# A change to a kernel

A Trainium2 kernel in raw Bass. Each change is traced through the code before it is run; then its result is given, and at the end why.

## The inputs

From the reference program:

~~~python
D_MODEL = 1024
BATCH = 1
SEQ = 256
DEPTH = 2
EPS = 1e-6
D_MIX = D_MODEL
LRU_WIDTH = D_MIX // 2
LRU_BLOCKS = 8
LRU_BLOCK_W = LRU_WIDTH // LRU_BLOCKS
LRU_C = 8.0
CONV_W = 4
N_HEADS = 8
QK_NOPE = 64
QK_ROPE = 32
V_HEAD = 64
Q_LORA = 256
KV_LORA = 128
ROPE_THETA = 10000.0
Q_BLOCK = 128
IN_SPLITS = (LRU_WIDTH, 2 * LRU_WIDTH, 2 * LRU_WIDTH + Q_LORA,
             2 * LRU_WIDTH + Q_LORA + KV_LORA)
IN_COLS = 2 * LRU_WIDTH + Q_LORA + KV_LORA + QK_ROPE
D_FF_DENSE = 2816
N_EXPERTS = 8
TOP_K = 2
D_FF_EXPERT = 1792
N_DENSE = (DEPTH + 1) // 2
N_MOE = DEPTH // 2
kernel_name = "hymba_rglru_mla_moe_trunk"
_drawn_inputs = setup_inputs
def setup_inputs(seed: int = 0) -> dict:
    key = jax.random.key(seed)
    ks = jax.random.split(key, 32)
    f32 = jnp.float32
    def nrm(k, shape, fan_in):
        return jax.random.normal(k, shape, f32) * (fan_in ** -0.5)
    def gain(k, shape):
        return 1.0 + 0.02 * jax.random.normal(k, shape, f32)
    def bias(k, shape):
        return 0.02 * jax.random.normal(k, shape, f32)
    u = jax.random.uniform(ks[10], (DEPTH, LRU_WIDTH), f32, minval=0.9, maxval=0.999)
    a0 = u ** (1.0 / LRU_C)
    lru_lambda = jnp.log(a0) - jnp.log1p(-a0)
    return {
        "x": jax.random.normal(ks[0], (BATCH, SEQ, D_MODEL), f32),
        "positions": jnp.broadcast_to(jnp.arange(SEQ, dtype=jnp.int32), (BATCH, SEQ)),
        "norm_mix": gain(ks[1], (DEPTH, D_MODEL)),
        "w_in": nrm(ks[2], (DEPTH, D_MODEL, IN_COLS), D_MODEL),
        "conv_w": nrm(ks[3], (DEPTH, CONV_W, LRU_WIDTH), CONV_W),
        "conv_b": bias(ks[4], (DEPTH, LRU_WIDTH)),
        "lru_wa": nrm(ks[5], (DEPTH, LRU_BLOCKS, LRU_BLOCK_W, LRU_BLOCK_W), LRU_BLOCK_W),
        "lru_ba": bias(ks[6], (DEPTH, LRU_BLOCKS, LRU_BLOCK_W)),
        "lru_wx": nrm(ks[7], (DEPTH, LRU_BLOCKS, LRU_BLOCK_W, LRU_BLOCK_W), LRU_BLOCK_W),
        "lru_bx": bias(ks[8], (DEPTH, LRU_BLOCKS, LRU_BLOCK_W)),
        "lru_lambda": lru_lambda,
        "q_norm": gain(ks[11], (DEPTH, Q_LORA)),
        "w_uq": nrm(ks[12], (DEPTH, Q_LORA, N_HEADS * (QK_NOPE + QK_ROPE)), Q_LORA),
        "kv_norm": gain(ks[13], (DEPTH, KV_LORA)),
        "w_ukv": nrm(ks[14], (DEPTH, KV_LORA, N_HEADS * (QK_NOPE + V_HEAD)), KV_LORA),
        "w_out": nrm(ks[15], (DEPTH, D_MIX, D_MODEL), D_MIX),
        "norm_ffn": gain(ks[16], (DEPTH, D_MODEL)),
        "dense_w_gate": nrm(ks[17], (N_DENSE, D_MODEL, D_FF_DENSE), D_MODEL),
        "dense_w_up": nrm(ks[18], (N_DENSE, D_MODEL, D_FF_DENSE), D_MODEL),
        "dense_w_down": nrm(ks[19], (N_DENSE, D_FF_DENSE, D_MODEL), D_FF_DENSE),
        "router_w": nrm(ks[20], (N_MOE, D_MODEL, N_EXPERTS), D_MODEL),
        "expert_w_gate": nrm(ks[21], (N_MOE, N_EXPERTS, D_MODEL, D_FF_EXPERT), D_MODEL),
        "expert_w_up": nrm(ks[22], (N_MOE, N_EXPERTS, D_MODEL, D_FF_EXPERT), D_MODEL),
        "expert_w_down": nrm(ks[23], (N_MOE, N_EXPERTS, D_FF_EXPERT, D_MODEL), D_FF_EXPERT),
        "norm_final": gain(ks[24], (D_MODEL,)),
    }
def setup_inputs(seed=0):
    import zlib
    import numpy as np
    out = dict(_drawn_inputs(seed))
    spreads = {}
    factors = {'lru_ba': 21.452, 'lru_bx': 8.0, 'q_norm': 5.045, 'kv_norm': 3.364, 'norm_final': 8.116}
    for name, (base, spread) in spreads.items():
        noise = np.random.default_rng([zlib.crc32(name.encode()), seed]).standard_normal(out[name].shape)
        drawn = base * np.exp(spread * noise) if base else spread * noise
        out[name] = __import__('jax').numpy.asarray(drawn.astype(out[name].dtype))
    for name, factor in factors.items():
        out[name] = (out[name] * factor).astype(out[name].dtype)
    return out
~~~

## The kernel

This version passes the check below. Parts that the changes do not touch are left out, as marked.

~~~python
import math
from contextlib import ExitStack
import numpy as np
import concourse.bass as bass
from concourse import mybir
P = 128
BF16 = mybir.dt.bfloat16
F32, F32R, I32, U32 = mybir.dt.float32, mybir.dt.float32r, mybir.dt.int32, mybir.dt.uint32
ALU = mybir.AluOpType
ACT = mybir.ActivationFunctionType
AX = mybir.AxisListType.X
EPS = 1e-6
# ... lines 13 to 16 left out
HALF = QK_ROPE // 2
ROPE_THETA = 10000.0
TOP_K = 2
LRU_C = 8.0
# ... lines 21 to 24 left out
MASKED = -1e30
def trunk(nc, x, positions, norm_mix, w_in, conv_w, conv_b, lru_wa, lru_ba, lru_wx, lru_bx,
          lru_lambda, q_norm, w_uq, kv_norm, w_ukv, w_out, norm_ffn, dense_w_gate, dense_w_up,
          dense_w_down, router_w, expert_w_gate, expert_w_up, expert_w_down, norm_final, out):
    DEPTH, D, IN_COLS = w_in.shape
    SEQ = x.shape[1]
    NB = SEQ // P
    KT = D // P
    LW = conv_w.shape[2]
    LT = LW // P
# ... lines 35 to 37 left out
    E = expert_w_gate.shape[1]
# ... lines 39 to 41 left out
    MORE = (NB * P * TOP_K) // (P + 1)
    JOBS = E + MORE
# ... lines 44 to 63 left out
    with ctx:
        def sb(name, shape, dt=F32):
            return ctx.enter_context(nc.sbuf_tensor(name, shape, dt))
        def sem(name):
            return ctx.enter_context(nc.semaphore(name))
# ... lines 69 to 71 left out
        xs = sb("xs", [P, NB, D])
        xn = sb("xn", [P, NB, D])
# ... lines 74 to 99 left out
        ident = sb("ident", [P, P])
        mask = sb("mask", [P, 3 * P])
        rows = yg[0:102, 3, 0:P]
        prm = sb("prm", [P, 102])
        lru_c = sb("lru_c", [P, 4, DEPTH * LT])
        pos_i = sb("pos_i", [P, NB], I32)
        pos_f = sb("pos_f", [P, NB])
# ... lines 107 to 109 left out
        trig_in = yg[:, 2, 0:2 * NB * HALF].rearrange("p (w b n) -> p w b n", w=2, b=NB)
        trig = sb("trig", [P, 2, NB, HALF])
        ssq = sb("ssq", [P, NB])
        mean = sb("mean", [P, NB])
        rstd = sb("rstd", [P, NB])
# ... lines 115 to 122 left out
        grow = xc[:, :, :].rearrange("p t n -> p (t n)")
# ... lines 124 to 126 left out
        def over(name, shape, dt=F32R):
            at = (expert_at[0] + 31) // 32 * 32
            expert_at[0] = at + (2 if dt == BF16 else 4) * int(np.prod(shape[1:]))
# ... lines 130 to 145 stand in the diff
        rw = gg[:, 3, 0:KT * E]
        rw_hi, rw_lo = (w[:, 0, 1, 0:KT * E] for w in (sm_hi, sm_lo))
        lg, top, topi, topf = (gg[:, 2, 16 * k:16 * k + 16].rearrange("p (b e) -> p b e", b=NB) for k in range(4))
# ... lines 149 to 151 left out
        gates, place = (gg[:, 3, 80 + NB * JOBS * k:80 + NB * JOBS * (k + 1)].rearrange("p (b e) -> p b e", b=NB) for k in range(2))
        i8 = sb("i8", [P, E])
        dif = sb("dif", [P, NB])
# ... lines 155 to 157 left out
        jobs = sb("jobs", [1, 4], I32)
        bank = [ctx.enter_context(nc.psum_tensor(f"bank{i}", [P, 512], F32)) for i in range(8)]
        landed = [sem(f"landed{i}") for i in range(RAW)]
        hi_made, lo_made = sem("hi_made"), sem("lo_made")
        used = sem("used")
        x_in, rows_in, pos_in, rw_in, wout_s = sem("x_in"), sem("rows_in"), sem("pos_in"), sem("rw_in"), sem("stored")
        bd_in, grow_in = sem("bd_in"), sem("grow_in")
        bd_zero, consts = sem("bd_zero"), sem("consts")
        prm_t, prm_r = sem("prm_t"), sem("prm_r")
        lam_e, lru_r = sem("lam_e"), sem("lru_r")
        angle_r, trig_r = sem("angle_r"), sem("trig_r")
        ss_r, rstd_r, xn_a, xn_v = sem("ss_r"), sem("rstd_r"), sem("xn_a"), sem("xn_v")
        nT, nT_hi, nT_lo = sem("nT"), sem("nT_hi"), sem("nT_lo")
        xl_r, yg_r = sem("xl_r"), sem("yg_r")
        zss_r, zrstd_r, cn_r, kr_r, kr_c = sem("zss_r"), sem("zrstd_r"), sem("cn_r"), sem("kr_r"), sem("kr_c")
        cT, cT_hi, cT_lo = sem("cT"), sem("cT_hi"), sem("cT_lo")
        q_c, q_r, k_a, k_v = sem("q_c"), sem("q_r"), sem("k_a"), sem("k_v")
        xc_r, gate_p, gate_t = sem("xc_r"), sem("gate_p"), sem("gate_t")
        decay_r, a_r = sem("decay_r"), sem("a_r")
        sq_r, gin_r, gth_r, gg_r, iw_r = sem("sq_r"), sem("gin_r"), sem("gth_r"), sem("gg_r"), sem("iw_r")
        lru_o, lru_hi, lru_lo = sem("lru_o"), sem("lru_hi"), sem("lru_lo")
        qkT_p, qkT_r, s_p, s_r, p_r, pn_r, pT_p, pT_r, o_p, o_hi, o_lo = (
            sem("qkT_p"), sem("qkT_r"), sem("s_p"), sem("s_r"), sem("p_r"), sem("pn_r"), sem("pT_p"),
            sem("pT_r"), sem("o_p"), sem("o_hi"), sem("o_lo"))
        mix_r, first_rows = sem("mix_r"), sem("first_rows")
        gu_p, sg_r, hid_r, hT_p, hT_hi, hT_lo = (
            sem("gu_p"), sem("sg_r"), sem("hid_r"), sem("hT_p"), sem("hT_hi"), sem("hT_lo"))
        y_r = sem("y_r")
# ... lines 186 to 194 stand in the diff
            n = [0]
            def step(*ins):
                n[0] += 1
                ins[-1].then_inc(s, 1)
                eng.wait_ge(s, n[0])
# ... lines 200 to 283 left out
        def act_unit_ops(act, nb, u0, gu_done):
# ... lines 285 to 292 left out
            def turned(s):
                for b in range(nb):
                    act.wait_ge(hT_p, u0 + nb * s + b + 1)
                    o = b if nb == 2 else s % 2
                    act.activation(sm_hi[:, s % SLOTS, b, :], bank[6 + o][:, 0:FW], ACT.Copy).then_inc(hT_hi, 1)
            return finish, turned
        def vec_unit_ops(dve, nb, u0):
# ... lines 300 to 304 left out
            def turned(s):
                for b in range(nb):
                    dve.wait_ge(hT_hi, u0 + nb * s + b + 1)
                    o = b if nb == 2 else s % 2
                    dve.tensor_tensor(sm_lo[:, s % SLOTS, b, :], bank[6 + o][:, 0:FW],
                                      sm_hi[:, s % SLOTS, b, :].bitcast(F32), ALU.subtract).then_inc(hT_lo, 1)
            return finish, turned
        block = ctx.enter_context(nc.Block())
        @block.sync
        def _(sp):
            for b in range(NB):
                sp.dma_start(xs[:, b, :], x[0, b * P:(b + 1) * P, :]).then_inc(x_in, 16)
            r0 = 0
            for v in (norm_mix.rearrange("l (k p) -> (l k) p", p=P),
                      norm_ffn.rearrange("l (k p) -> (l k) p", p=P),
                      conv_w.rearrange("l j (t p) -> (l j t) p", p=P),
                      conv_b.rearrange("l (t p) -> (l t) p", p=P),
# ... lines 322 to 326 left out
                sp.dma_start(rows[r0:r0 + v.shape[0], :], v).then_inc(rows_in, 16)
                r0 += v.shape[0]
            sp.dma_start(pos_i[:, :], positions.rearrange("o (b p) -> p (o b)", p=P),
                         allow_slow_non_contiguous=True).then_inc(pos_in, 16)
            def load_mix(l):
                first = FIRST["mix", l]
                for c, (wd, k, src) in enumerate(mix_sources(l)):
                    if first + c >= RAW:
                        sp.wait_ge(lo_made, first + c - RAW + 1)
                    s = raw_slot(first, c)
                    dst = raw[:, s, 0:k * wd].rearrange("p (k n) -> p k n", k=k)
                    for j in range(2):
                        ks, ns = ((slice(j * k // 2, (j + 1) * k // 2), slice(0, wd)) if k > 1 else
                                  (slice(0, 1), slice(j * wd // 2, (j + 1) * wd // 2)))
                        sp.dma_start(dst[:, ks, ns], src[:, ks, ns]).then_inc(landed[s], 16)
# ... lines 342 to 346 left out
            sp.wait_ge(bd_zero, 1)
            load_gates(0)
            load_mix(0)
            sp.wait_ge(gate_p, 1)
# ... lines 351 to 358 left out
            sp.wait_ge(jobs_r, 1)
            last = sp.value_load(jobs[0:1, 0:1], min_val=E - 1, max_val=E - 1 + MORE)
# ... lines 361 to 364 left out
            for b in range(NB):
                sp.wait_ge(out_r, b + 1)
                sp.dma_start(out[0, b * P:(b + 1) * P, :], xn[:, b, :]).then_inc(wout_s, 16)
            sp.wait_ge(wout_s, 16 * NB)
        @block.gpsimd
        def _(pool):
# ... lines 371 to 377 left out
            pool.affine_select(out=ident[:], in_=ident[:], compare_op=ALU.not_equal, fill=1.0, base=0,
                               pattern=[[-1, P]], channel_multiplier=1)
            step(pool.memset(mask[:], 0.0))
            for c in (0, 2 * P):
                pool.affine_select(out=mask[:, c:c + P], in_=mask[:, c:c + P], compare_op=ALU.is_ge,
                                   fill=MASKED, base=0, pattern=[[-1, P]], channel_multiplier=1)
            pool.iota(i8[:], pattern=[[1, E]], base=0, channel_multiplier=0,
                      allow_small_or_imprecise_dtypes=True).then_inc(consts, 1)
            def rms(k):
                for b in range(NB):
                    pool.wait_ge(ss_r, NB * k + b + 1)
                    step(pool.tensor_scalar(mean[:, b:b + 1], ssq[:, b:b + 1], 1.0 / D, EPS, ALU.mult, ALU.add))
                    pool.tensor_tensor(rstd[:, b:b + 1], mean[:, b:b + 1], mhalf[:, 0:1], ALU.pow).then_inc(rstd_r, 1)
            for l in range(DEPTH):
                rms(2 * l)
                pool.wait_ge(zss_r, l + 1)
                for w, n in enumerate((QL, KVL)):
                    ins = pool.tensor_scalar(zmean[:, w, :], zssq[:, w, :], 1.0 / n, EPS, ALU.mult, ALU.add)
# ... lines 396 to 399 left out
                step(pool.tensor_scalar(gg[:], gg[:], 0.044715, 1.0, ALU.mult, ALU.add))
# ... lines 401 to 406 left out
                step(pool.tensor_scalar(gg[:], gg[:], 1.0, 1.0, ALU.mult, ALU.add))
                pool.tensor_tensor(gg[:], gg[:], yg[:], ALU.mult).then_inc(gg_r, 1)
                pool.wait_ge(gate_t, l + 1)
# ... lines 410 to 431 stand in the diff
        def _(act):
            step = stepper(act, a_ch)
            def hi(first, c, width=CHUNK, i=0):
                act.wait_ge(landed[raw_slot(first, c)], 32 * raw_turn(first, c, i))
                if isinstance(i, int) and i == 0 and first + c < SPLIT:
                    pass
                else:
# ... lines 439 to 448 stand in the diff
                for j in range(4):
                    act.wait_ge(nT, 4 * k + j + 1)
                    for t in range(2):
                        kt = 2 * j + t
# ... lines 453 to 464 stand in the diff
                    hi(first, 0, 4 * ZT)
                    hi(first, 1, 4 * ZT)
                    norm(2 * l, y_r, 1)
# ... lines 468 to 475 stand in the diff
                for b in range(NB):
                    act.activation(cn[:, b, 0:QL], bank[b][:, 0:QL], ACT.Square, accum_out=zssq[:, 0, b:b + 1])
# ... lines 478 to 481 left out
                for j in range(2):
                    ins = act.activation(xl[:, 2 * j:2 * j + 2, CONV_W - 1:],
                                         bank[4 + j][:].rearrange("p (t n) -> p t n", t=2), ACT.Copy)
                ins.then_inc(xl_r, 1)
                act.wait_ge(cT, l + 1)
                for t in range(CT):
                    g = 96 + 2 * l + t if t < QL // P else 100 + l
                    ins = act.activation(c_hi[:, t, :], bank[2 + t // 2][:, (t % 2) * SEQ:(t % 2 + 1) * SEQ], ACT.Copy,
                                         scale=prm[:, g:g + 1])
# ... lines 491 to 501 left out
                act.wait_ge(lru_r, 1)
                for t in range(LT):
                    c = l * LT + t
                    act.activation(ta[:, t, :], bank[t // 2][:, (t % 2) * SEQ:(t % 2 + 1) * SEQ], ACT.Tanh,
                                   scale=0.5, bias=lru_c[:, 1, c:c + 1])
                    ins = act.activation(tb[:, t, :], bank[2 + t // 2][:, (t % 2) * SEQ:(t % 2 + 1) * SEQ], ACT.Tanh,
                                         scale=0.5, bias=lru_c[:, 2, c:c + 1])
# ... lines 509 to 515 left out
                def decay():
                    act.wait_ge(gate_t, l + 1)
                    for t in range(LT):
                        c = l * LT + t
                        ins = act.activation(tr[:, t, :], ta[:, t, :], ACT.Tanh, scale=lru_c[:, 0, c:c + 1],
                                             bias=lru_c[:, 0, c:c + 1])
                    ins.then_inc(decay_r, 1)
                def gelu_and_root():
                    act.wait_ge(gin_r, l + 1)
                    act.activation(gg[:], gg[:], ACT.Tanh, scale=math.sqrt(2.0 / math.pi)).then_inc(gth_r, 1)
                    act.wait_ge(decay_r, l + 1)
                    act.activation(ts[:], tr[:], ACT.Sqrt, scale=-1.0).then_inc(sq_r, 1)
                def recurrence():
                    for t in range(LT):
                        c = l * LT + t
                        ins = act.activation(ta[:, t, :], ta[:, t, :], ACT.Exp, scale=lru_c[:, 3, c:c + 1],
                                             bias=lru_c[:, 3, c:c + 1])
                    ins.then_inc(a_r, 1)
                def qk_turn(h):
# ... lines 535 to 538 left out
                    act.activation(qkT[:, h % 2, :], bank[h % 2][0:QK, :], ACT.Copy).then_inc(qkT_r, 1)
                def exps(h):
                    n = N_HEADS * l + h
                    act.wait_ge(s_r, n + 1)
                    for j, (c0, c1) in enumerate(((0, P), (P, 3 * P))):
                        ins = act.activation(pr[:, h % 2, c0:c1], pr[:, h % 2, c0:c1], ACT.Exp, scale=SCALE,
                                             bias=nmx[:, h % 2, j:j + 1], accum_out=rs[:, h % 2, j:j + 1])
                    ins.then_inc(p_r, 1)
                def p_turn(h):
# ... lines 548 to 551 left out
                    act.activation(pT[:, h % 2, :], bank[4 + h % 2][:, 0:3 * P], ACT.Copy).then_inc(pT_r, 1)
                def o_split(g):
                    act.wait_ge(o_p, N_HEADS * l + 4 * g + 4)
                    act.activation(act_hi[:, LT + 2 * g:LT + 2 * g + 2, :],
                                   bank[6 + g][:].rearrange("p (t n) -> p t n", t=2), ACT.Copy).then_inc(o_hi, 1)
                for i in range(N_HEADS + 3):
# ... lines 558 to 571 left out
                    if i == 6:
                        act.wait_ge(lru_o, l + 1)
                        act.activation(act_hi[:, 0:LT, :], ts[:], ACT.Copy).then_inc(lru_hi, 1)
                    if i == 7:
                        o_split(0)
                hi(first, 10)
                o_split(1)
                hi(first, 11)
                f0 = EXPERT0 if l else FIRST["dense", 0]
                hi(f0, 0)
                hi(f0, 1)
                norm(2 * l + 1, mix_r, 1, NB * l)
                if l == 0:
                    norm_split(1, 16)
                    ffn(act_unit_ops(act, NB, 0, lambda s: nth(f0, DENSE_ORDER.index(("gu", s, 1))) + 1), DENSE_UNITS, lambda c: hi(f0, c))
                else:
                    act.wait_ge(rw_in, 16)
                    act.activation(rw_hi, rw, ACT.Copy).then_inc(rw_h, 1)
                    norm_split(3, 24)
# ... lines 591 to 600 stand in the diff
            def gathered(j):
                act.wait_ge(xT_p, j + 1)
                for k in range(2):
                    ins = act.activation(act_hi[:, 4 * k:4 * k + 4, 0:P],
                                         bank[k][:].rearrange("p (k n) -> p k n", k=4), ACT.Copy)
                ins.then_inc(xT_hi, 1)
# ... lines 607 to 619 stand in the diff
                job_rest(unit_ops(i), lambda c: hi(EXPERT0, c, i=i), lambda: None,
                         lambda: gathered(i + 1) if more else None,
                         lambda: hi(EXPERT0, 0, i=i + 1) if more else None)
# ... lines 623 to 626 left out
            act.wait_ge(jobs_r, 1)
            last = act.value_load(jobs[0:1, 0:1], min_val=E - 1, max_val=E - 1 + MORE)
            with act.Fori(0, last) as i:
# ... lines 630 to 636 stand in the diff
            def lo(first, c, width=CHUNK, i=0):
                s = split_slot(first, c)
                dve.wait_ge(hi_made, nth(first, c, i) + 1)
                dve.tensor_tensor(w_lo[:, s, 0:width], raw[:, raw_slot(first, c), 0:width],
                                  w_hi[:, s, 0:width].bitcast(F32), ALU.subtract).then_inc(lo_made, 1)
            def norm(k):
                dve.wait_ge(rstd_r, NB * k + 2)
                dve.tensor_scalar(xn[:, 1, :], xs[:, 1, :], rstd[:, 1:2], None, ALU.mult).then_inc(xn_v, 1)
            def norm_split(k, gain0):
                for j in range(4):
                    dve.wait_ge(nT_hi, 4 * k + j + 1)
                    for t in range(2):
                        kt = 2 * j + t
                        ins = dve.scalar_tensor_tensor(out=act_lo[:, kt, :], in0=bank[4 * (k % 2) + j][:, t * SEQ:(t + 1) * SEQ],
                                                       scalar=prm[:, gain0 + kt:gain0 + kt + 1],
                                                       in1=act_hi[:, kt, :].bitcast(F32), op0=ALU.mult, op1=ALU.subtract)
                    ins.then_inc(nT_lo, 1)
            dve.wait_ge(prm_t, 1)
            dve.tensor_copy(prm[:], bank[0][:, 0:102]).then_inc(prm_r, 1)
            dve.wait_ge(pos_in, 16)
            step(dve.tensor_copy(pos_f[:], pos_i[:]))
            dve.wait_ge(consts, 1)
            for b in range(NB):
                ins = dve.tensor_scalar(ang[:, b, :], inv[:], pos_f[:, b:b + 1], None, ALU.mult)
            step(ins)
            rnd = 1.5 * 2.0 ** 23
            for w in range(2):
                ins = dve.tensor_scalar(turn[:, w], ang, 1.0 / (2 * math.pi), 0.25 * w, ALU.mult, ALU.add)
            step(ins)
            step(dve.tensor_scalar(turn, turn, rnd, -rnd, ALU.add, ALU.add))
            c1 = 6.28125
            c2 = float(np.float32(2 * math.pi - c1))
            for w in range(2):
                ins = dve.scalar_tensor_tensor(out=trig_in[:, w], in0=turn[:, w], scalar=-c1, in1=ang, op0=ALU.mult, op1=ALU.add)
            step(ins)
            step(dve.scalar_tensor_tensor(out=trig_in, in0=turn, scalar=-c2, in1=trig_in, op0=ALU.mult, op1=ALU.add))
# ... lines 673 to 685 stand in the diff
                ra, rb = rope_a[:, 0:heads, :], rope_b[:, 0:heads, :]
                for j in range(2):
                    hs = slice(HALF * j, HALF * j + HALF)
# ... lines 689 to 691 left out
                dve.tensor_tensor(dst[:, :, 0:HALF], ra[:, :, 0:HALF], rb[:, :, HALF:], ALU.subtract)
                return dve.tensor_tensor(dst[:, :, HALF:], ra[:, :, HALF:], rb[:, :, 0:HALF], ALU.add)
            for l in range(DEPTH):
                first = FIRST["mix", l]
# ... lines 696 to 703 stand in the diff
                for b in range(NB):
                    dve.tensor_scalar(cn[:, b, 0:QL], bank[b][:, 0:QL], zrstd[:, 0, b:b + 1], None, ALU.mult)
# ... lines 706 to 713 left out
                def conv(j):
                    for t in range(LT):
                        w = 32 + (l * CONV_W + j) * LT + t
                        src = xl[:, t, j:j + SEQ]
                        if j == CONV_W - 1:
                            cb = 64 + l * LT + t
                            ins = dve.tensor_scalar(xc[:, t, :], src, prm[:, w:w + 1], prm[:, cb:cb + 1], ALU.mult, ALU.add)
# ... lines 721 to 742 left out
                def lru_part(i):
# ... lines 744 to 751 left out
                    elif i == 2:
# ... lines 753 to 756 left out
                        dve.scalar_tensor_tensor(out=ts[:], in0=ts[:], scalar=0.25, in1=gg[:], op0=ALU.mult, op1=ALU.mult).then_inc(lru_o, 1)
# ... lines 758 to 794 left out
                def o_split(g):
                    dve.wait_ge(o_hi, 2 * l + g + 1)
                    a = slice(LT + 2 * g, LT + 2 * g + 2)
                    dve.tensor_tensor(act_lo[:, a, :], bank[6 + g][:].rearrange("p (t n) -> p t n", t=2),
                                      act_hi[:, a, :].bitcast(F32), ALU.subtract).then_inc(o_lo, 1)
                for i in range(N_HEADS + 3):
# ... lines 801 to 808 left out
                    if i == 7:
                        dve.wait_ge(lru_hi, l + 1)
                        dve.tensor_tensor(act_lo[:, 0:LT, :], ts[:], act_hi[:, 0:LT, :].bitcast(F32), ALU.subtract).then_inc(lru_lo, 1)
# ... lines 812 to 819 left out
                for b in range(NB):
# ... lines 821 to 824 left out
                    ins.then_inc(mix_r, 1)
                norm(2 * l + 1)
                if l == 0:
# ... lines 828 to 832 left out
                    for b in range(NB):
# ... lines 834 to 837 left out
                        ins.then_inc(y_r, 1)
            dve.wait_ge(rw_h, 1)
            dve.tensor_tensor(rw_lo, rw, rw_hi.bitcast(F32), ALU.subtract).then_inc(rw_r, 1)
            norm_split(3, 24)
# ... lines 842 to 848 left out
            dve.tensor_tensor(dif[:].unsqueeze(2), top[:, :, 0:1], top[:, :, 1:2], ALU.subtract).then_inc(lg_r, 1)
# ... lines 850 to 853 left out
            for b in range(NB):
                for k in range(TOP_K):
# ... lines 856 to 863 stand in the diff
            step(dve.tensor_scalar(tw[:, 0, :], tw[:, 0, :], 0.5, 0.5, ALU.mult, ALU.add))
            for b in range(NB):
                ins = dve.tensor_scalar(gates[:, b, 0:E], oh[:, 0, b, :], tw[:, 0, b:b + 1], None, ALU.mult)
            step(ins)
            for b in range(NB):
                ins = dve.scalar_tensor_tensor(out=gates[:, b, 0:E], in0=oh[:, 1, b, :], scalar=tw[:, 1, b:b + 1], in1=gates[:, b, 0:E],
                                               op0=ALU.mult, op1=ALU.add)
            step(ins)
            dve.wait_ge(place_p, 1)
            over, upto = (jb[:, k, :] for k in range(2))
            dve.tensor_scalar(over, bank[1][:, NB * E:(NB + 1) * E], P + 0.5, None, ALU.is_gt).then_inc(sc_r, 1)
            step(dve.scalar_tensor_tensor(out=place[:, :, 0:E], in0=bank[1][:, 0:NB * E].rearrange("p (b e) -> p b e", b=NB),
                                          scalar=1.0, in1=pick, op0=ALU.add, op1=ALU.mult))
            step(dve.tensor_scalar(place[:, :, 0:E], place[:, :, 0:E], -1.0, None, ALU.add))
            def matrix(j):
# ... lines 879 to 896 stand in the diff
            for j in range(MORE):
                ins = dve.scalar_tensor_tensor(out=hit[j], in0=upto, scalar=float(j + 1), in1=over, op0=ALU.is_equal, op1=ALU.mult)
            step(ins)
            dve.tensor_scalar(jf[:, 0:1], upto[0:1, E - 1:E], float(E - 1), None, ALU.add)
# ... lines 901 to 903 left out
            step(dve.tensor_reduce(jf[:, 1:1 + MORE], jb[0:1, 5:5 + MORE, :], AX, ALU.add))
            dve.tensor_copy(jobs[:], jf[:]).then_inc(jobs_r, 1)
            for j in range(MORE):
                for b in range(NB):
                    dve.scalar_tensor_tensor(out=wide[:, 0, j, b, :], in0=place[:, b, 0:E], scalar=1.0 - P, in1=hit[j], op0=ALU.add, op1=ALU.mult)
                    ins = dve.tensor_tensor(wide[:, 1, j, b, :], gates[:, b, 0:E], hit[j], ALU.mult)
            step(ins)
            for j in range(MORE):
                dve.tensor_reduce(place[:, :, E + j], wide[:, 0, j], AX, ALU.add)
                ins = dve.tensor_reduce(gates[:, :, E + j], wide[:, 1, j], AX, ALU.add)
            step(ins)
            step(dve.tensor_scalar(place[:, :, E:E + MORE], place[:, :, E:E + MORE], -1.0, None, ALU.add))
            def gathered(j):
                dve.wait_ge(xT_hi, j + 1)
                for k in range(2):
                    a = slice(4 * k, 4 * k + 4)
                    ins = dve.tensor_tensor(act_lo[:, a, 0:P], bank[k][:].rearrange("p (k n) -> p k n", k=4),
                                            act_hi[:, a, 0:P].bitcast(F32), ALU.subtract)
                ins.then_inc(xT_lo, 1)
            def outputs(i):
# ... lines 924 to 939 stand in the diff
                         lambda: lo(EXPERT0, 0, i=i + 1) if more else None)
                if more:
                    job_start(vec_unit_ops(dve, 1, DENSE_U + UNITS * (i + 1)), lambda c: lo(EXPERT0, c, i=i + 1),
                              lambda: outputs(i), lambda: add(i))
            gathered(0)
            job_start(vec_unit_ops(dve, 1, DENSE_U), lambda c: lo(EXPERT0, c) if c > 2 else None, lambda: None, lambda: None)
            last = dve.value_load(jobs[0:1, 0:1], min_val=E - 1, max_val=E - 1 + MORE)
            with dve.Fori(0, last) as i:
                job(i, True)
# ... lines 949 to 960 stand in the diff
                pe.wait_ge(lo_made, nth(first, c, i) + 1)
                return split_slot(first, c)
# ... lines 963 to 966 left out
            def ffn_products(nb, units, order, first, u0, i):
                y0 = 0 if nb == 2 else 2
                def gate_up(s):
# ... lines 970 to 974 left out
                    for k in range(2):
# ... lines 976 to 979 left out
                        for b in range(nb):
                            o = bank[4 + (b if nb == 2 else s % 2)]
                            m = slice(b * P, (b + 1) * P)
                            for kk in range(4):
                                kt = 4 * k + kk
# ... lines 985 to 1019 left out
            def norm_turn(k):
                for b, normed in enumerate((xn_a, xn_v)):
                    pe.wait_ge(normed, k + 1)
# ... lines 1023 to 1027 left out
            pe.wait_ge(consts, 1)
            pe.wait_ge(rows_in, 16 * 9)
            pe.transpose(bank[0][:, 0:102], rows, ident[0:102, 0:102]).then_inc(prm_t, 1)
            pe.wait_ge(prm_r, 1)
            for l in range(DEPTH):
                first = FIRST["mix", l]
                norm_turn(2 * l)
                for k in range(2):
# ... lines 1036 to 1039 left out
                    for kk in range(4):
                        kt = 4 * k + kk
# ... lines 1042 to 1046 left out
                def wide_product(chunks, banks):
                    for c, k in chunks:
# ... lines 1049 to 1051 left out
                        for kk in range(4):
                            kt = 4 * k + kk
# ... lines 1054 to 1138 left out
                def out_product(c):
                    s = chunk(first, 8 + c)
                    for b in range(NB):
                        for kk in range(2):
                            kt = 2 * c + kk
# ... lines 1144 to 1181 left out
            for kt in range(KT):
                if kt % 2 == 0:
                    pe.wait_ge(nT_lo, 4 * 3 + kt // 2 + 1)
# ... lines 1185 to 1189 left out
            for b in range(NB):
                ins = pe.transpose(bank[1][:, b * E:(b + 1) * E], lgT[:, b * P:(b + 1) * P], ident[0:E, 0:E])
            ins.then_inc(lg_p, 1)
            pe.wait_ge(pick_r, 1)
            pe.wait_ge(consts, 2)
            pe.matmul(bank[1][:, 0:E], before, pick[:, 0, :], start=True, stop=True)
            pe.matmul(bank[1][:, E:2 * E], before, pick[:, 1, :], start=True, stop=False)
            pe.matmul(bank[1][:, E:2 * E], ones, pick[:, 0, :], start=False, stop=True)
            for b in range(NB):
                ins = pe.matmul(bank[1][:, 2 * E:3 * E], ones, pick[:, b, :], start=(b == 0), stop=(b == NB - 1))
# ... lines 1200 to 1202 left out
            def gather(j):
                pe.wait_ge(sel_r, j + 1)
                for kt in range(KT):
# ... lines 1206 to 1212 stand in the diff
                pe.wait_ge(yg_lo, i + 1)
                for b in (1, 0):
                    for j in range(2):
                        w = slice(512 * j, 512 * (j + 1))
                        pe.matmul(bank[2 * b + j][:], sel_t[:, b, :], y_lo[:, w], start=True, stop=False)
                        ins = pe.matmul(bank[2 * b + j][:], sel_t[:, b, :], y_hi[:, w], start=False, stop=True)
                ins.then_inc(sc_p, 1)
            def job_begin(j):
                gate_up, turn, down = products(j)
                pe.wait_ge(xT_lo, j + 1)
# ... lines 1223 to 1232 stand in the diff
                gate_up, turn, down = products(i)
                for s in range(2, UNITS):
                    gate_up(s)
                    if s == 2:
# ... lines 1237 to 1243 stand in the diff
                turn(UNITS - 1)
                down(UNITS - 2)
                down(UNITS - 1)
# ... lines 1247 to 1253 stand in the diff
            last = pe.value_load(jobs[0:1, 0:1], min_val=E - 1, max_val=E - 1 + MORE)
            with pe.Fori(0, last) as i:
                job(i, True)
            job(last, False)
_INS = ['x', 'positions', 'norm_mix', 'w_in', 'conv_w', 'conv_b', 'lru_wa', 'lru_ba', 'lru_wx', 'lru_bx',
        'lru_lambda', 'q_norm', 'w_uq', 'kv_norm', 'w_ukv', 'w_out', 'norm_ffn', 'dense_w_gate',
        'dense_w_up', 'dense_w_down', 'router_w', 'expert_w_gate', 'expert_w_up', 'expert_w_down',
# ... lines 1261 to 1273 left out
~~~

## The check

Each version is built for the chip and then run in the instruction-level simulator with its race detector on. The run must end, and the outputs must be finite and agree with the reference within bounds. A version can fail by a data race, a semaphore race, a deadlock, NaN or inf, wrong values, a read of memory that it has not written, or a refusal by the build. The simulator fills memory that was never written with NaN and refuses most reads of bytes that still belong to an earlier tile.

## Change 1, to the kernel above

~~~diff
--- before.py
+++ after.py
@@ -130,16 +130,15 @@
             assert expert_at[0] <= mixer_end
             return nc.alloc_sbuf_tensor_at(name, shape, dt, offset=at)
         y_hi, y_lo = over("y_hi", [P, D]), over("y_lo", [P, D])
-        sel = over("sel", [P, NB, P], F32)
         sel_t = over("sel_t", [P, NB, P])
         xg = [over(f"xg{k}", [P, NB, D], BF16) for k in range(3)]
-        sel_b = over("sel_b", [P, NB, P], BF16)
+        sel = over("sel", [P, NB, P], BF16)
         xgain = over("xgain", [P, NB, D], F32)
         wide = over("wide", [P, 2, MORE, NB, E], F32)
         lgT = nc.alloc_sbuf_tensor_at("lgT", [E, SEQ], F32, offset=(expert_at[0] + 31) // 32 * 32)
         expert_at[0] = (expert_at[0] + 31) // 32 * 32 + 4 * SEQ
         cur = over("cur", [P, 2, NB], F32)
-        ygate = over("ygate", [P, 1], F32)
+        ident_b = over("ident_b", [P, P], BF16)
         before = gg[:, 0, 0:P]
         ones = gg[:, 0, P:2 * P]
         slot = gg[:, 1, 0:P]
@@ -186,9 +185,9 @@
         rw_h, rw_r, lg_p, lg_r, tw_r, pick_r, place_p, jobs_r, xg_r, lgT_r = (
             sem("rw_h"), sem("rw_r"), sem("lg_p"), sem("lg_r"), sem("tw_r"), sem("pick_r"),
             sem("place_p"), sem("jobs_r"), sem("xg_r"), sem("lgT_r"))
-        sel_r, xT_p, xT_hi, xT_lo, sT_p, sT_r, yg_hi, yg_lo, sc_p, sc_r, xg_a, xg_v, cur_r = (
+        sel_r, xT_p, xT_hi, xT_lo, sT_p, sT_r, yg_hi, yg_lo, sc_p, sc_r, xg_a, xg_v, cur_r, gate_r = (
             sem("sel_r"), sem("xT_p"), sem("xT_hi"), sem("xT_lo"), sem("sT_p"), sem("sT_r"),
-            sem("yg_hi"), sem("yg_lo"), sem("sc_p"), sem("sc_r"), sem("xg_a"), sem("xg_v"), sem("cur_r"))
+            sem("yg_hi"), sem("yg_lo"), sem("sc_p"), sem("sc_r"), sem("xg_a"), sem("xg_v"), sem("cur_r"), sem("gate_r"))
         out_r = sem("out_r")
         a_ch, v_ch, g_ch = sem("scalar_step"), sem("vector_step"), sem("pool_step")
         def stepper(eng, s):
@@ -410,22 +409,24 @@
                 pool.wait_ge(xc_r, l + 1)
                 step(pool.tensor_scalar(tb[:], tb[:], 1.0, 1.0, ALU.mult, ALU.add))
                 pool.tensor_tensor(tb[:], tb[:], xc[:], ALU.mult).then_inc(iw_r, 1)
+                if l == DEPTH - 1:
+                    pool.wait_ge(lru_o, DEPTH)
+                    pool.dma_start(rw.rearrange("p (k e) -> p k e", k=KT), router_w[0].rearrange("(k p) e -> p k e", p=P)).then_inc(rw_in, 16)
+                    pool.dma_start(grow, norm_ffn[1].partition_broadcast(P)).then_inc(grow_in, 16)
+                    step(pool.memset(before, 1.0))
+                    pool.affine_select(out=before, in_=before, compare_op=ALU.is_gt, fill=0.0, base=0,
+                                       pattern=[[1, P]], channel_multiplier=-1)
+                    pool.memset(ones, 1.0)
+                    pool.iota(slot, pattern=[[1, P]], base=0, channel_multiplier=0,
+                              allow_small_or_imprecise_dtypes=True).then_inc(consts, 1)
                 rms(2 * l + 1)
-            pool.wait_ge(lru_o, DEPTH)
-            pool.dma_start(rw.rearrange("p (k e) -> p k e", k=KT), router_w[0].rearrange("(k p) e -> p k e", p=P)).then_inc(rw_in, 16)
-            pool.dma_start(grow, norm_ffn[1].partition_broadcast(P)).then_inc(grow_in, 16)
-            step(pool.memset(before, 1.0))
-            pool.affine_select(out=before, in_=before, compare_op=ALU.is_gt, fill=0.0, base=0,
-                               pattern=[[1, P]], channel_multiplier=-1)
-            pool.memset(ones, 1.0)
-            pool.iota(slot, pattern=[[1, P]], base=0, channel_multiplier=0,
-                      allow_small_or_imprecise_dtypes=True).then_inc(consts, 1)
-            pool.wait_ge(xn_a, 2 * DEPTH)
-            pool.wait_ge(xn_v, 2 * DEPTH)
             pool.wait_ge(grow_in, 16)
-            step(pool.tensor_tensor(xgain[:, 0, :], xn[:, 0, :], grow, ALU.mult))
-            step(pool.tensor_tensor(xgain[:, 1, :], xn[:, 1, :], grow, ALU.mult))
-            pool.nop().then_inc(xg_r, 1)
+            for b, normed in enumerate((xn_a, xn_v)):
+                pool.wait_ge(normed, 2 * DEPTH)
+                if b == 0:
+                    pool.tensor_copy(ident_b[:], ident[:])
+                pool.tensor_tensor(xgain[:, b, :], xn[:, b, :], grow, ALU.mult).then_inc(xg_r, 1)
+            pool.wait_ge(xg_r, NB)
             pool.dma_start(grow, norm_final.partition_broadcast(P)).then_inc(grow_in, 16)
             rms(2 * DEPTH)
         @block.scalar
@@ -439,10 +440,12 @@
                     act.wait_ge(used, nth(first, c, i) - SPLIT + 1)
                 act.activation(w_hi[:, split_slot(first, c), 0:width], raw[:, raw_slot(first, c), 0:width],
                                ACT.Copy).then_inc(hi_made, 1)
-            def norm(k, ready, by, before=0):
+            def squares(ready, by, before=0):
                 for b in range(NB):
                     act.wait_ge(ready, before + by * (b + 1))
                     act.activation(xn[:, b, :], xs[:, b, :], ACT.Square, accum_out=ssq[:, b:b + 1]).then_inc(ss_r, 1)
+            def norm(k, ready, by, before=0):
+                squares(ready, by, before)
                 act.wait_ge(rstd_r, NB * k + 1)
                 act.activation(xn[:, 0, :], xs[:, 0, :], ACT.Copy, scale=rstd[:, 0:1]).then_inc(xn_a, 1)
             def norm_split(k, gain0):
@@ -453,12 +456,6 @@
                         ins = act.activation(act_hi[:, kt, :], bank[4 * (k % 2) + j][:, t * SEQ:(t + 1) * SEQ], ACT.Copy,
                                              scale=prm[:, gain0 + kt:gain0 + kt + 1])
                     ins.then_inc(nT_hi, 1)
-            act.wait_ge(prm_r, 1)
-            act.activation(lru_c[:, 0, :], prm[:, 88:96], ACT.Exp, scale=-1.0).then_inc(lam_e, 1)
-            act.wait_ge(lam_e, 1)
-            act.activation(lru_c[:, 0, :], lru_c[:, 0, :], ACT.Ln, bias=1.0).then_inc(lam_e, 1)
-            act.wait_ge(angle_r, 1)
-            act.activation(trig[:], trig_in, ACT.Sin).then_inc(trig_r, 1)
             for l in range(DEPTH):
                 first = FIRST["mix", l]
                 if l:
@@ -468,8 +465,15 @@
                 else:
                     norm(0, x_in, 16)
                     hi(first, 0, 4 * ZT)
+                    act.wait_ge(prm_r, 1)
+                norm_split(2 * l, l * KT)
+                if l == 0:
                     hi(first, 1, 4 * ZT)
-                norm_split(2 * l, l * KT)
+                    act.activation(lru_c[:, 0, :], prm[:, 88:96], ACT.Exp, scale=-1.0).then_inc(lam_e, 1)
+                    act.wait_ge(lam_e, 1)
+                    act.activation(lru_c[:, 0, :], lru_c[:, 0, :], ACT.Ln, bias=1.0).then_inc(lam_e, 1)
+                    act.wait_ge(angle_r, 1)
+                    act.activation(trig[:], trig_in, ACT.Sin).then_inc(trig_r, 1)
                 hi(first, 2)
                 hi(first, 3)
                 act.wait_ge(used, first + 2)
@@ -591,10 +595,13 @@
                     hi(EXPERT0, 2)
                     act.wait_ge(lg_r, 1)
                     act.activation(tw[:, 0, :], dif[:], ACT.Tanh, scale=0.5).then_inc(tw_r, 1)
-                    act.wait_ge(xg_r, 1)
-                    act.activation(xg[0][:], xgain[:], ACT.Copy).then_inc(xg_a, 1)
-                    act.wait_ge(xg_v, 1)
-                    act.activation(xg[1][:], xgain[:], ACT.Copy).then_inc(xg_a, 1)
+                    for k in range(2):
+                        for b in range(NB):
+                            if k:
+                                act.wait_ge(xg_v, b + 1)
+                            else:
+                                act.wait_ge(xg_r, b + 1)
+                            act.activation(xg[k][:, b, :], xgain[:, b, :], ACT.Copy).then_inc(xg_a, 1)
             def unit_ops(j):
                 return act_unit_ops(act, 1, DENSE_U + UNITS * j,
                                     lambda s: nth(EXPERT0, EXPERT_ORDER.index(("gu", s, 1)), j) + 1)
@@ -607,13 +614,12 @@
             def outputs(i):
                 act.wait_ge(used, nth(EXPERT0, PER_JOB, i))
                 for k in range(2):
-                    ins = act.activation(y_hi[:, 512 * k:512 * k + 512], bank[2 + k][:], ACT.Copy, scale=ygate[:, 0:1])
+                    ins = act.activation(y_hi[:, 512 * k:512 * k + 512], bank[2 + k][:], ACT.Copy)
                 ins.then_inc(yg_hi, 1)
             def matrix(j):
                 act.wait_ge(sT_p, j + 1)
                 if not isinstance(j, int):
                     act.wait_ge(sc_p, j)
-                act.activation(ygate[:], bank[7][:, NB * P:NB * P + 1], ACT.Copy)
                 act.activation(sel_t[:], bank[7][:, 0:NB * P].rearrange("p (b n) -> p b n", b=NB),
                                ACT.Copy).then_inc(sT_r, 1)
             def job(i, more):
@@ -630,7 +636,7 @@
                 job(i, True)
             job(last, False)
             outputs(last)
-            norm(2 * DEPTH, sc_r, 0, last + 2)
+            squares(sc_r, 1, NB * last + 1)
         @block.vector
         def _(dve):
             step = stepper(dve, v_ch)
@@ -673,13 +679,6 @@
             step(dve.tensor_scalar(trig_in[:, 1], trig_in[:, 1], math.pi / 2, None, ALU.add))
             lim = 3.1415925
             dve.tensor_scalar(trig_in, trig_in, lim, -lim, ALU.min, ALU.max).then_inc(angle_r, 1)
-            dve.wait_ge(prm_r, 1)
-            dve.tensor_scalar(lru_c[:, 1:3, :], prm[:, 72:88].rearrange("p (w c) -> p w c", w=2), 0.5, None, ALU.mult)
-            dve.wait_ge(lam_e, 2)
-            dve.tensor_scalar(lru_c[:, 3, :], lru_c[:, 0, :], -LRU_C / 2, None, ALU.mult)
-            step(dve.tensor_scalar(lru_c[:, 0, :], lru_c[:, 0, :], -LRU_C / 4, None, ALU.mult))
-            dve.tensor_copy(dif[:], pos_f[:]).then_inc(lru_r, 1)
-            dve.wait_ge(trig_r, 1)
             def rope(dst, src, b, heads):
                 sin = trig[:, 0, b, :].unsqueeze(1).to_broadcast([P, heads, HALF])
                 cos = trig[:, 1, b, :].unsqueeze(1).to_broadcast([P, heads, HALF])
@@ -696,8 +695,16 @@
                 norm(2 * l)
                 if l == 0:
                     lo(first, 0, 4 * ZT)
+                norm_split(2 * l, l * KT)
+                if l == 0:
                     lo(first, 1, 4 * ZT)
-                norm_split(2 * l, l * KT)
+                    dve.wait_ge(prm_r, 1)
+                    dve.tensor_scalar(lru_c[:, 1:3, :], prm[:, 72:88].rearrange("p (w c) -> p w c", w=2), 0.5, None, ALU.mult)
+                    dve.wait_ge(lam_e, 2)
+                    dve.tensor_scalar(lru_c[:, 3, :], lru_c[:, 0, :], -LRU_C / 2, None, ALU.mult)
+                    step(dve.tensor_scalar(lru_c[:, 0, :], lru_c[:, 0, :], -LRU_C / 4, None, ALU.mult))
+                    dve.tensor_copy(dif[:], pos_f[:]).then_inc(lru_r, 1)
+                    dve.wait_ge(trig_r, 1)
                 lo(first, 2)
                 lo(first, 3)
                 dve.wait_ge(zrstd_r, l + 1)
@@ -856,8 +863,9 @@
                     ins = dve.tensor_scalar(oh[:, k, b, :], i8[:], topf[:, b, k:k + 1], None, ALU.is_equal)
             step(ins)
             dve.tensor_tensor(pick, oh[:, 0], oh[:, 1], ALU.add).then_inc(pick_r, 1)
-            dve.wait_ge(xg_a, 1)
-            dve.tensor_tensor(xgain[:], xgain[:], xg[0][:], ALU.subtract).then_inc(xg_v, 1)
+            for b in range(NB):
+                dve.wait_ge(xg_a, b + 1)
+                dve.tensor_tensor(xgain[:, b, :], xgain[:, b, :], xg[0][:, b, :], ALU.subtract).then_inc(xg_v, 1)
             dve.wait_ge(tw_r, 1)
             dve.tensor_scalar(tw[:, 1, :], tw[:, 0, :], -0.5, 0.5, ALU.mult, ALU.add).then_inc(tw_r, 1)
             dve.wait_ge(tw_r, 2)
@@ -879,18 +887,17 @@
                 if not isinstance(j, int):
                     dve.wait_ge(sT_p, j)
                 for b in range(NB):
-                    dve.tensor_copy(cur[:, 0, b:b + 1], place[:, b, bass.ds(j, 1)])
-                    ins = dve.tensor_copy(cur[:, 1, b:b + 1], gates[:, b, bass.ds(j, 1)])
+                    ins = dve.tensor_copy(cur[:, 0, b:b + 1], place[:, b, bass.ds(j, 1)])
                 ins.then_inc(cur_r, 1)
                 dve.wait_ge(cur_r, j + 1)
                 for b in range(NB):
-                    dve.tensor_scalar(sel_b[:, b, :], slot, cur[:, 0, b:b + 1], None, ALU.is_equal)
                     ins = dve.tensor_scalar(sel[:, b, :], slot, cur[:, 0, b:b + 1], None, ALU.is_equal)
                 ins.then_inc(sel_r, 1)
             dve.wait_ge(consts, 2)
             matrix(0)
-            dve.wait_ge(xg_a, 2)
-            dve.tensor_tensor(xg[2][:], xgain[:], xg[1][:], ALU.subtract).then_inc(xg_v, 1)
+            for b in range(NB):
+                dve.wait_ge(xg_a, NB + b + 1)
+                dve.tensor_tensor(xg[2][:, b, :], xgain[:, b, :], xg[1][:, b, :], ALU.subtract).then_inc(xg_v, 1)
             lo(EXPERT0, 2)
             hit = [jb[:, 2 + j, :] for j in range(MORE)]
             step(dve.tensor_tensor_scan(upto, over, over, 0.0, ALU.add, ALU.max))
@@ -924,16 +931,20 @@
                 dve.wait_ge(yg_hi, i + 1)
                 for k in range(2):
                     w = slice(512 * k, 512 * k + 512)
-                    ins = dve.scalar_tensor_tensor(out=y_lo[:, w], in0=bank[2 + k][:], scalar=ygate[:, 0:1],
-                                                   in1=y_hi[:, w].bitcast(F32), op0=ALU.mult, op1=ALU.subtract)
+                    ins = dve.tensor_tensor(y_lo[:, w], bank[2 + k][:], y_hi[:, w].bitcast(F32), ALU.subtract)
                 ins.then_inc(yg_lo, 1)
             def add(i):
+                for b in range(NB):
+                    ins = dve.tensor_copy(cur[:, 1, b:b + 1], gates[:, b, bass.ds(i, 1)])
+                ins.then_inc(gate_r, 1)
+                dve.wait_ge(gate_r, i + 1)
                 dve.wait_ge(sc_p, i + 1)
-                for b in (1, 0):
+                for b in range(NB):
                     for j in range(2):
-                        ins = dve.tensor_tensor(xs[:, b, 512 * j:512 * j + 512], xs[:, b, 512 * j:512 * j + 512],
-                                                bank[2 * b + j][:], ALU.add)
-                ins.then_inc(sc_r, 1)
+                        w = slice(512 * j, 512 * j + 512)
+                        ins = dve.scalar_tensor_tensor(out=xs[:, b, w], in0=bank[2 * b + j][:], scalar=cur[:, 1, b:b + 1],
+                                                       in1=xs[:, b, w], op0=ALU.mult, op1=ALU.add)
+                    ins.then_inc(sc_r, 1)
             def job(i, more):
                 job_rest(vec_unit_ops(dve, 1, DENSE_U + UNITS * i), lambda c: lo(EXPERT0, c, i=i),
                          lambda: matrix(i + 1) if more else None, lambda: gathered(i + 1) if more else None,
@@ -949,12 +960,11 @@
             job(last, False)
             outputs(last)
             add(last)
-            norm(2 * DEPTH)
             dve.wait_ge(grow_in, 32)
-            dve.wait_ge(xn_v, 2 * DEPTH + 1)
-            dve.wait_ge(xn_a, 2 * DEPTH + 1)
             for b in range(NB):
-                dve.tensor_tensor(xn[:, b, :], xn[:, b, :], grow, ALU.mult).then_inc(out_r, 1)
+                dve.wait_ge(rstd_r, NB * 2 * DEPTH + b + 1)
+                dve.scalar_tensor_tensor(out=xn[:, b, :], in0=xs[:, b, :], scalar=rstd[:, b:b + 1], in1=grow,
+                                         op0=ALU.mult, op1=ALU.mult).then_inc(out_r, 1)
         @block.tensor
         def _(pe):
             def chunk(first, c, i=0):
@@ -1206,7 +1216,7 @@
                     f = slice(kt * P, (kt + 1) * P)
                     for b in range(NB):
                         for k in (2, 1, 0):
-                            ins = pe.matmul(bank[kt // 4][:, (kt % 4) * P:(kt % 4 + 1) * P], xg[k][:, b, f], sel_b[:, b, :],
+                            ins = pe.matmul(bank[kt // 4][:, (kt % 4) * P:(kt % 4 + 1) * P], xg[k][:, b, f], sel[:, b, :],
                                             start=(b == 0 and k == 2), stop=(b == NB - 1 and k == 0))
                 ins.then_inc(xT_p, 1)
             def scatter(i):
@@ -1223,10 +1233,7 @@
                 gate_up(0)
                 gate_up(1)
                 for b in range(NB):
-                    pe.transpose(bank[7][:, b * P:(b + 1) * P], sel[:, b, :], ident[:])
-                for b in range(NB):
-                    ins = pe.matmul(bank[7][:, NB * P:NB * P + 1], sel[:, b, :], cur[:, 1, b:b + 1],
-                                    start=(b == 0), stop=(b == NB - 1))
+                    ins = pe.matmul(bank[7][:, b * P:(b + 1) * P], sel[:, b, :], ident_b[:], start=True, stop=True)
                 ins.then_inc(sT_p, 1)
                 turn(0)
             def job(i, more):
@@ -1237,7 +1244,7 @@
                         pe.wait_ge(sT_r, i + 1)
                     turn(s - 1)
                     if s == 2:
-                        pe.wait_ge(sc_r, i + 1)
+                        pe.wait_ge(sc_r, NB * i + 1)
                     down(s - 2)
                 if more:
                     gather(i + 1)
@@ -1247,7 +1254,7 @@
                 if more:
                     job_begin(i + 1)
                 scatter(i)
-            pe.wait_ge(xg_v, 2)
+            pe.wait_ge(xg_v, 2 * NB)
             gather(0)
             job_begin(0)
             pe.wait_ge(jobs_r, 1)
~~~

### Trace

1. Hunks in order.
   - Allocation: F32 `sel` goes, `sel_b` is renamed `sel` (BF16), `ygate` goes, `ident_b` [P, P] BF16 arrives.
   - Semaphore `gate_r` is added.
   - Pool: the router load, `grow` load and `before`/`ones`/`slot` constants move ahead of the last `rms(2 * l + 1)`. `xgain` is made per block, with `xg_r` counting NB. `ident_b` is written.
   - Scalar: `squares` is split out of `norm`. The start-up `lru_c` and `Sin` work moves behind `norm_split(0)`. xg splits go per block. `ygate` goes. The last norm becomes squares only.
   - Vector: the same start-up move. xg goes per block, `cur[:, 1]` moves to `add`, the gate is applied in `add`, `sc_r` rises NB per job, and the final norm is fused with the gain.
   - Tensor: `gather` uses the BF16 `sel`, the transposes become matmuls with `ident_b`, and the `sc_r` and `xg_v` thresholds change.

2. Space. `sel` F32 gave up 2·128·4 = 1024 bytes per partition. `ident_b` adds 256 where `ygate` had 4. Every later `over` buffer slides down 1024 bytes and the end falls. All of them stay inside the earlier extent, so no new bytes are claimed.

3. Who writes `ident_b` before PE reads it? Pool runs `pool.tensor_copy(ident_b[:], ident[:])`, then the b=0 `xgain` product with `xg_r`. Each Q7 core takes its share of instructions in order, and completion needs all eight, so that increment covers the copy. Scalar waits `xg_r`, raises `xg_a`, Vector raises `xg_v`, and PE waits `xg_v` 2·NB before `job_begin(0)`. `ident_b` is ordered.

4. Could `ident_b` or `xgain[:, 0]` land on live mixer bytes, now that only `xn_a` is awaited for b=0? `xn_a` = 4 follows `norm(2 * l + 1, mix_r, 1, NB * l)`, whose squares wait for both blocks' `mix_r`. The mixer's output has been added by then. `xgain[:, 1]` waits `xn_v`, which guards `xn[:, 1]`.

5. Moved constants. `pool.wait_ge(lru_o, DEPTH)` still precedes them. `lru_o` sits on the Vector instruction that reads `gg`, and that instruction needs the `iw_r` product that reads `xc`. Pool has issued `iw_r` already, so no cycle forms. Is `gg` or `xc` aliased by attention scratch after `lru_o`? Those allocation lines are left out; no printed attention line uses either name after it. `consts` still reaches 2 through increments of one engine. The second `grow` load waits `xg_r` = 2, after both reads of `grow`, and the first load has been awaited at 16.

6. xg counts at NB=2. Scalar: `xg_r` 1, 2 give `xg_a` 1, 2; `xg_v` 1, 2 give `xg_a` 3, 4. Vector: `xg_a` 1, 2 give `xg_v` 1, 2; `xg_a` 3, 4 give `xg_v` 3, 4. PE waits 4. Vector's second read of `xgain` follows its own subtraction through Scalar, so that same-engine read is closed. Scalar issues `tw_r` before these waits, and Vector's subtraction needs only `xg_a`, so there is no cycle.

7. Removed start-up waits: Scalar lost `prm_r`, `lam_e`, `angle_r` ahead of the loop; Vector lost `prm_r`, `lam_e` 2, `trig_r`. Scalar now runs `norm(0)`, `hi(0)`, then waits `prm_r` before reading `prm` in `norm_split`. Vector's `norm_split` waits `nT_hi`, which comes after that, and it wrote `prm` itself. PE's `norm_turn(0)` writes banks 0 to 3 only after its own `prm_r` wait.

8. Start-up deadlock? Vector computes angles without Scalar, then `norm(0)` gives `xn_v`. PE turns, Scalar gives `nT_hi`, then `hi(1)`, then `lam_e` 1 and 2, then `Sin`, with `angle_r` raised long before. Vector's `lo(1)` waits `hi_made` 2, which Scalar raises before the lam work. Vector then waits `lam_e` 2 and `trig_r`. Everything moves on.

9. `trig_in` and `rows` lie in `yg`. Vector waits `trig_r` before `lo(first, 2)`, and Scalar waits `used` past that chunk before its `yg` write, so a later `yg` write by either follows. Where `ang`, `turn` and `inv` live is left out. Scalar now overlaps those calculations while writing `xn`, `ssq` and `w_hi`; no printed line aliases them.

10. Does `norm(0, x_in, 16)` become a semaphore race? Two x loads share `x_in`, and the first wait is 16. The Trainium skill's DMA page says completion is not FIFO per issuing engine and that two DMAs in flight can fill one count. The wait and both loads are unchanged, and the removed `prm_r` wait depended on `rows_in`, which never ordered `x_in`. The change does bring the wait earlier in time, so a small risk stays with that line.

11. `sel_t` product. `pe.matmul(bank[7][:, b * P:(b + 1) * P], sel[:, b, :], ident_b[:], start=True, stop=True)` gives selᵀ, [slot, token], exact for 0 and 1, in F32. The second `start` clears only bits, not data, as the skill's PSUM page states, and neither group accumulates. Both operands are BF16 with K = 128. Scalar reads it after `sT_p`; PE's `sT_r` wait stands before `turn(1)`, the next user of bank 7.

12. Gate arithmetic. y is now ungated and split hi/lo. `sel_t` scatters it to tokens, and `add` multiplies each token row by `gates[:, b, i]`. A slot holds one token, so the product is the same. A token not placed in job i has an all-zero selection and adds zero, even where its gate is nonzero because of overflow.

13. `cur[:, 1]` in `add`: the copies end with `gate_r`, then `dve.wait_ge(gate_r, i + 1)`. There is one increment per job, so trips 0, middle and last meet 1, i+1 and last+1. PE no longer reads it; `cur[:, 0]` alone feeds `sel`. The write of `sel` waits `sT_p` j, after both PE readers of job j-1. The `scalar_tensor_tensor` has one PSUM input, which is legal.

14. `sc_r`: `over` gives 1, then each `add` gives 2. PE in job i waits 2i+1: 1 for i=0, 3 for i=1, meaning both blocks of job i-1 are read. Final squares wait 2·last+1+1 and +2, exactly the two last increments. The reversed block order is harmless, since `add` waits `sc_p` from after all four products.

15. Tail. `squares` b raises `ss_r` 8+b+1, `rms(4)` raises `rstd_r` to 8+b+1, and Vector waits that value before overwriting `xn[:, b, :]`. This orders the Square write, `rstd`, and Vector's own `xs` writes. `grow_in` 32 covers the last gain. Old `rstd` readers ended with `xn_a` and `xn_v`, which Pool awaited.

16. No fault follows from the printed lines. The riskiest new access is PE's read of `ident_b`, closed by `pe.wait_ge(xg_v, 2 * NB)`. The remaining doubt is the hidden aliases of steps 5 and 9 and the earlier `x_in` wait. The forecast is that the version should pass.

Verdict before the run: it passes the check (chance of passing: 82 in 100).

### Result

The version failed with a semaphore race.

~~~text
SemaphoreRace: Activation (I-858) waits for semaphore $110 x_in >= 16, which can be met by SP (I-64) (incremented it to 16) and also by SP (I-65) (incremented it to 32): on hardware the wait may pass after either.
~~~

## Trying a fix

Scalar's `x_in` wait for 16 in `norm(0, x_in, 16)` can pass after SP's I-64, which brings 16, or I-65, which brings 32. SP issues the two block loads without a wait between, so their partial increments can mix. Step 10 met this pair but wrote that the removed `prm_r` wait never ordered `x_in`. It did: `prm_r` needs `prm_t`, which needs all nine `rows_in` loads. These follow the x loads, and the 16-row `norm_mix` load spans 16 engines, each increment landing after that engine's earlier writes. `x_in` was already 32. Moving the `prm_r` wait behind the norm exposed the partial count. Waiting for `16 * NB` counts both loads; it needs no new semaphore and leaves the start-up move intact. Other moved waits count one engine's increments or awaited loads.

~~~diff
--- before.py
+++ after.py
@@ -464,5 +464,5 @@
                     norm(2 * l, y_r, 1)
                 else:
-                    norm(0, x_in, 16)
+                    norm(0, x_in, 0, 16 * NB)
                     hi(first, 0, 4 * ZT)
                     act.wait_ge(prm_r, 1)
~~~

With `by` 0 and `before` 16 * NB, both squares wait for 32, the total of both loads, so no increment is left uncounted. SP issues the loads unconditionally, so no deadlock follows. `ss_r`, `rstd_r` and `xn_a` keep their counts, and no space changes. Vector's read of block 1 still follows `rstd_r` 2. The remaining risk is a second fault hidden behind this one, such as an alias in left-out allocation lines. Chance of passing: 83 in 100.

The patched version passed the check.

The run confirms that counting both loads in Scalar's first wait removes the message and that nothing else in the change fails the check; the patched version was not run on a chip. The patch cures the fault: 32 is the full count of both loads. It gives up overlap of block 0's `Square` with block 1's load, which the moved start-up work does not need. One semaphore per block would be another place to mend.

## Why change 1 failed

The deciding rule is on the Trainium skill's DMA page: each engine that a DMA uses posts its own +1, and two DMAs in flight on one semaphore can fill a count between them. A wait for part of the total is safe where the increment it leaves out is ordered after the wait or after the counted ones. It is also safe where other waits have already proved that every load on the semaphore has landed, as here before the change.

Before the change, `act.wait_ge(prm_r, 1)` and `act.wait_ge(angle_r, 1)` stood ahead of `norm(0, x_in, 16)`, so both loads had landed by then.

A chip would be harmed too: `Square` could read rows of `xs[:, 0, :]` that have not landed (not run).

The trace in hindsight. Step 10 found the place and the rule, then closed it with "the removed `prm_r` wait depended on `rows_in`, which never ordered `x_in`". That is false. The removed `angle_r` wait ordered it as well: Vector waits `pos_in` before computing the angles, SP issues that load after both x loads, and its 128 partitions use 16 engines. That the checker reasons the same way is likely; the message does not say.

Step 7 listed the removed waits but followed them only to `prm` and the banks, not to `x_in`. "The wait and both loads are unchanged" is no closure when the waits ahead of them moved. Step 16's "No fault follows from the printed lines" is false as well: the `x_in` wait, both loads and the moved waits are all printed. It left the fault as a small doubt and forecast a pass.

To carry over. When a change moves waits from in front of a partial-count wait on a semaphore shared by several DMAs, check whether those moved waits were what proved all the DMAs had landed.
